# A change to a kernel

A Trainium2 kernel in Tile. Each change is traced through the code before it is run; then its result is given, and at the end why.

## The inputs

From the reference program:

~~~python
D_MODEL = 1024
BATCH = 1
SEQ = 1024
DEPTH = 2
HEAD_DIM = 64
BLOCK = 128
DIFF_HEADS = 6
DIFF_QK_DIM = HEAD_DIM // 2
DIFF_V_DIM = HEAD_DIM
DIFF_WIDTH = DIFF_HEADS * DIFF_V_DIM
GMLP_GROUPS = 4
GMLP_GROUP_DIM = 64
GMLP_WIDTH = GMLP_GROUPS * GMLP_GROUP_DIM
CHUNK = 128
SWA_HEADS = 6
SWA_KV_HEADS = 2
SWA_GROUP = SWA_HEADS // SWA_KV_HEADS
SWA_WIDTH = SWA_HEADS * HEAD_DIM
WINDOW = 128
MIX_WIDTH = DIFF_WIDTH + GMLP_WIDTH + SWA_WIDTH
IN_SIZES = (DIFF_HEADS * 2 * DIFF_QK_DIM, DIFF_HEADS * 2 * DIFF_QK_DIM, DIFF_WIDTH,
            GMLP_WIDTH, GMLP_WIDTH,
            SWA_WIDTH, SWA_KV_HEADS * HEAD_DIM, SWA_KV_HEADS * HEAD_DIM)
IN_WIDTH = 384 + 384 + 384 + 256 + 256 + 384 + 128 + 128
D_FF = ((-(-8 * D_MODEL // 3) + 255) // 256) * 256
PLE_DIM = 256
N_ATTN_HEADS = DIFF_HEADS + SWA_HEADS
ALIBI_MAX_EXP = 8.0
EPS = 1e-6
NEG_INF = -1e30
kernel_name = 'hybrid_parallel_group_encoder_block'
_drawn_inputs = setup_inputs
def setup_inputs(seed: int = 0) -> dict:
    key = jax.random.key(seed)
    ks = jax.random.split(key, 24)
    def nrm(k, shape, scale):
        return jax.random.normal(k, shape, jnp.float32) * scale
    def gain(k, shape):
        return 1.0 + 0.05 * jax.random.normal(k, shape, jnp.float32)
    L = DEPTH
    return {
        'x': nrm(ks[0], (BATCH, SEQ, D_MODEL), 1.0),
        'p': nrm(ks[1], (DEPTH, BATCH, SEQ, PLE_DIM), 1.0),
        'g_pre_mix': gain(ks[2], (L, D_MODEL)),
        'w_in': nrm(ks[3], (L, D_MODEL, IN_WIDTH), D_MODEL ** -0.5),
        'lam_q1': nrm(ks[4], (L, DIFF_QK_DIM), 0.1),
        'lam_k1': nrm(ks[5], (L, DIFF_QK_DIM), 0.1),
        'lam_q2': nrm(ks[6], (L, DIFF_QK_DIM), 0.1),
        'lam_k2': nrm(ks[7], (L, DIFF_QK_DIM), 0.1),
        'g_diff_sub': gain(ks[8], (L, DIFF_V_DIM)),
        'gmlp_ln_g': gain(ks[9], (L, GMLP_WIDTH)),
        'gmlp_ln_b': nrm(ks[10], (L, GMLP_WIDTH), 0.02),
        'w_spatial': nrm(ks[11], (L, GMLP_GROUPS, CHUNK, CHUNK), CHUNK ** -0.5),
        'b_spatial': gain(ks[12], (L, GMLP_GROUPS, CHUNK)),
        'swa_sinks': nrm(ks[13], (L, SWA_HEADS), 0.5),
        'w_out': nrm(ks[14], (L, MIX_WIDTH, D_MODEL), MIX_WIDTH ** -0.5),
        'g_post_mix': gain(ks[15], (L, D_MODEL)),
        'g_pre_ffn': gain(ks[16], (L, D_MODEL)),
        'w_ffn_in': nrm(ks[17], (L, D_MODEL, 2 * D_FF), D_MODEL ** -0.5),
        'w_ffn_out': nrm(ks[18], (L, D_FF, D_MODEL), D_FF ** -0.5),
        'g_post_ffn': gain(ks[19], (L, D_MODEL)),
        'w_ple_up': nrm(ks[20], (L, PLE_DIM, D_MODEL), PLE_DIM ** -0.5),
        'w_ple_gate': nrm(ks[21], (L, D_MODEL, D_MODEL), D_MODEL ** -0.5),
        'g_ple_gate': gain(ks[22], (L, D_MODEL)),
        'g_ple_post': gain(ks[23], (L, D_MODEL)),
    }
def setup_inputs(seed=0):
    import zlib
    import numpy as np
    out = dict(_drawn_inputs(seed))
    spreads = {}
    factors = {'lam_q2': 7.857, 'gmlp_ln_b': 5.204, 'swa_sinks': 5.932, 'g_ple_gate': 4.39}
    for name, (base, spread) in spreads.items():
        noise = np.random.default_rng([zlib.crc32(name.encode()), seed]).standard_normal(out[name].shape)
        drawn = base * np.exp(spread * noise) if base else spread * noise
        out[name] = __import__('jax').numpy.asarray(drawn.astype(out[name].dtype))
    for name, factor in factors.items():
        out[name] = (out[name] * factor).astype(out[name].dtype)
    return out
~~~

## The kernel

This version passes the check below. Parts that the changes do not touch are left out, as marked.

~~~python
import math
from contextlib import ExitStack
import numpy as np
import concourse.bass as bass
import concourse.tile as tile
from concourse import mybir
from concourse.masks import make_identity
from concourse._compat import with_exitstack
F32 = mybir.dt.float32
F32R = mybir.dt.float32r
F16 = mybir.dt.float16
BF16 = mybir.dt.bfloat16
I32 = mybir.dt.int32
AF = mybir.ActivationFunctionType
ALU = mybir.AluOpType
AX = mybir.AxisListType
P = 128
DM = 1024
S = 1024
NT = S // P
KT = DM // P
DEPTH = 2
HD = 64
DH = 6
SH = 6
GROUPS = 4
DFF = 2816
ND = DFF // P
PLE = 256
EPS = 1e-6
BIG = 1e32
HUGE = 3.0e38
C_AQ, C_AK, C_AV, C_BU, C_BV, C_CQ, C_CK, C_CV = 0, 384, 768, 1152, 1408, 1664, 2048, 2176
SLOPES = [float(np.exp2(np.float32(-8.0) * np.float32(k) / np.float32(12.0))) for k in range(1, 13)]
SWA_SLOPES, DIFF_SLOPES = SLOPES[:SH], SLOPES[SH:]
SCORE_BANKS = (0, 2)
PROJ_BANKS = (5, 6, 7)
AV_BANKS = (6, 7)
PT_BANKS = (4, 5)
FILL = "q03RrQ21"
FILL_FIRST = 5
STACK_AT = {11: (2,), 20: (3, 4, 5)}
WIDE_P = set(range(2, 28, 3)) | set(range(28, 38))
MIX_LAG = 3
GAINS_AT = 44
WO_AT = 37
BUFS = {"W": 6, "F": 2, "raw": 2, "A": 7, "P": 4, "PT": 3, "G": 2, "O": 3, "lay": 1}
# ... lines 48 to 55 left out
):
    nc = tc.nc
    sb = ctx.enter_context(tc.tile_pool(name="sb", bufs=1))
    psp = ctx.enter_context(tc.tile_pool(name="ps", bufs=1, space=bass.MemoryType.PSUM))
    drp = ctx.enter_context(tc.tile_pool(name="dr", bufs=1, space=bass.MemoryType.DRAM))
    uid = [0]
    def nm(s):
        uid[0] += 1
        return f"{s}_{uid[0]}"
    def new(tag, shape, dt=F32):
        return sb.tile(shape, dt, tag=tag, name=nm(tag), bufs=BUFS[tag])
    def stat(k):
        if spos[0] + k > 256:
            spos[0] = 0
        spos[0] += k
        return stats[:, spos[0] - k : spos[0]]
    banks = psp.tile([P, 8, 512], F32, name="banks")
    stamp, held = list(range(8)), set()
    def pick(starts, width, hold):
        ok = [i for i in starts if not held & set(range(i, i + width))]
        i = min(ok, key=lambda j: max(stamp[j : j + width]))
        for j in range(i, i + width):
            stamp[j] = max(stamp) + 1
            if hold:
                held.add(j)
        return i
    def pbank2(hold=False):
        i = pick(SCORE_BANKS, 2, hold)
        return banks[:, i : i + 2]
    def pbank(among=range(4, 8), hold=False):
        i = pick(among, 1, hold)
        b = banks[:, i]
        bank_of[id(b)] = (i, b)
        return b
    bank_of = {}
    def pfree(b):
        i = bank_of[id(b)][0]
        held.discard(i)
        stamp[i] = max(stamp) + 1
    def region(dt=F32):
        return new("A", [P, 4, 1024], dt)
    def rows_regions():
        a = [region(), region()]
        def row(t):
            return a[t // 4][:, t % 4]
        row.a = a
        return row
    def x_regions():
        x = [[region(F32R) for _ in range(2)] for _ in range(2)]
        return x, lambda t: (x[t // 4][0][:, t % 4], x[t // 4][1][:, t % 4])
    stats = sb.tile([P, 256], F32, name="stats")
    spos = [0]
    ident = sb.tile([P, P], F32, name="ident")
    make_identity(nc, ident)
    neghalf = sb.tile([P, 8], F32, name="neghalf")
    nc.vector.memset(neghalf, -0.5)
    dist = sb.tile([P, 1920], F16, name="dist")
    wtab = sb.tile([P, 384], BF16, name="wtab")
    qscale = sb.tile([P, 8], F32, name="qscale")
# ... lines 115 to 119 left out
    x1_d = [[drp.tile([P, DM], F32, name=f"x1_{l}_{t}") for t in range(NT)] for l in range(DEPTH)]
    x3_d = [[drp.tile([P, DM], F32, name=f"x3_{l}_{t}") for t in range(NT)] for l in range(DEPTH - 1)]
    e_d = [[drp.tile([P, DM], F32, name=f"e_{l}_{t}") for t in range(NT)] for l in range(DEPTH)]
    f_d = [[drp.tile([P, 2, 512], F32, name=f"f_{l}_{d}") for d in range(ND)] for l in range(DEPTH)]
    pre_d = [[drp.tile([P, 2, S], F32, name=f"pre_{l}_{b}") for b in range(6)] for l in range(DEPTH)]
    def x_src(l, t):
        return x[0, t * P : (t + 1) * P, :] if l == 0 else x3_d[l - 1][t]
    def split(hi, lo, src, eng):
        nc.scalar.activation(hi, src, AF.Copy)
        eng.tensor_tensor(lo, src, hi.bitcast(F32), op=ALU.subtract)
    def pair(tag):
        if tag in "WF":
            w = new(tag, [P, 2, 1024], F32R)
            return w[:, 0], w[:, 1]
        return new(tag, [P, 1024], F32R), new(tag, [P, 1024], F32R)
    def unit(tag, pieces, eng=nc.vector, r=None, w=None):
        r = new("raw", [P, 1024]) if r is None else r
        for view, src in pieces(r):
            nc.sync.dma_start(view, src)
        w = pair(tag) if w is None else w
        split(w[0], w[1], r, eng)
        return w
    def cols_unit(tag, w, c0, eng=nc.vector):
        return unit(tag, lambda r: [(r.rearrange("p (k c) -> p k c", c=P),
                                     w[:, c0 : c0 + P].rearrange("(k p) c -> p k c", p=P))], eng)
    def rows_unit(tag, w, k, eng=nc.vector, r=None, to=None):
        return unit(tag, lambda r: [(r, w[k * P : (k + 1) * P, :])], eng, r, to)
    def rstd(ss, k, n):
        v = stat(k)
        nc.vector.tensor_scalar(v, ss, 1.0 / n, EPS, op0=ALU.mult, op1=ALU.add)
        r = stat(k)
        nc.gpsimd.tensor_tensor(r, v, neghalf[:, :k], op=ALU.pow)
        return r
    def norm(dst, src, junk, g):
        ss = stat(1)
        nc.scalar.activation(junk, src, AF.Square, accum_out=ss)
        r = rstd(ss, 1, DM)
        nc.vector.scalar_tensor_tensor(dst, src, r, g, op0=ALU.mult, op1=ALU.mult)
    def transposes(src, hf):
        pt = pbank()
        for j in range(4):
            c = (hf * 4 + j) * P
            nc.tensor.transpose(pt[:, j * P : (j + 1) * P], src[:, c : c + P], ident)
        return pt
    def to_X(src, dst):
        for hf in range(2):
            pt = transposes(src, hf)
            hi = dst[0][:, hf * 512 : (hf + 1) * 512]
            nc.scalar.activation(hi, pt, AF.Copy)
            nc.vector.tensor_tensor(dst[1][:, hf * 512 : (hf + 1) * 512], pt, hi.bitcast(F32), op=ALU.subtract)
    def gain(tag, g, l, t=None):
        t = new(tag, [P, DM]) if t is None else t
        nc.sync.dma_start(t, g[l : l + 1, :].to_broadcast([P, DM]))
        return t
    def rows_step(ps, x, units, k, halves=(0, 1)):
        for a, b in ((0, 0), (0, 1), (1, 0)):
            for hf in halves:
                nc.tensor.matmul(ps[:, hf], x[a][:, k * P : (k + 1) * P], units[k][b][:, hf * 512 : (hf + 1) * 512],
                                 start=(k == 0 and a == 0 and b == 0), stop=(k == len(units) - 1 and a == 1))
    def rows_mm(units, x):
        done = {}
        def get(t):
            if t not in done:
                done[t] = pbank2()
                for k in range(len(units)):
                    rows_step(done[t], x(t), units, k)
            return done[t]
        return get
    def cols_mm(po, w, half):
        for k in range(KT):
            for a, b in ((0, 0), (0, 1), (1, 0)):
                nc.tensor.matmul(po, w[a][:, k * P : (k + 1) * P],
                                 X[half][b][:, :, k * P : (k + 1) * P],
                                 start=(k == 0 and a == 0 and b == 0), stop=(k == KT - 1 and a == 1))
    def ple_prep(l, tags):
        pT = [pair("P") for _ in range(2)]
        for hf in range(2):
# ... lines 197 to 210 left out
    def ple_up(l, t, wup, pT, tag):
        ev = new(tag, [P, 2, 512])
        for hf in range(2):
            pe = pbank()
            for k in range(2):
                for a, b in ((0, 0), (0, 1), (1, 0)):
                    nc.tensor.matmul(pe, pT[k][a][:, t * P : (t + 1) * P], wup[k][b][:, hf * 512 : (hf + 1) * 512],
                                     start=(k == 0 and a == 0 and b == 0), stop=(k == 1 and a == 1))
            nc.scalar.activation(ev[:, hf], pe, AF.Copy)
        nc.sync.dma_start(e_d[l][t], ev)
    def load_wb(l, k):
        win = w_in[l]
        rows = slice(k * P, (k + 1) * P)
        return unit("W" if k < 6 else "F", lambda r: [
            (r[:, 0:384], win[rows, C_AV : C_AV + 384]),
            (r[:, 384:512], win[rows, C_CV : C_CV + 128]),
            (r[:, 512:1024], win[rows, C_BU : C_BU + 512])])
    T = rows_regions()
# ... lines 229 to 249 left out
    for l in range(DEPTH):
        lam_init = 0.8 - 0.6 * math.exp(-0.3 * l)
        win = w_in[l]
        lay = sb.tile([P, 288], F32, tag="lay", name=nm("lay"), bufs=BUFS["lay"])
# ... lines 254 to 275 left out
        nc.sync.dma_start(lng, gmlp_ln_g[l : l + 1, :].to_broadcast([P, 256]))
        nc.sync.dma_start(lnb, gmlp_ln_b[l : l + 1, :].to_broadcast([P, 256]))
        pw = pbank()
        for g in range(GROUPS):
            nc.tensor.transpose(pw[:, g * P : (g + 1) * P], wsr[:, g * P : (g + 1) * P], ident)
        nc.scalar.activation(wsT, pw, AF.Copy)
        wb = wb if l == 0 else []
        while len(wb) < KT:
            wb.append(load_wb(l, len(wb)))
        bmm = rows_mm(wb, xt)
        V = region()
        def vt(t, c0, n):
            c0 += (t % 2) * 512
            return V[:, t // 2, c0 : c0 + n]
        for t in range(NT):
            ps = bmm(t)
            nc.scalar.activation(vt(t, 0, 512), ps[:, 0], AF.Copy)
            nc.scalar.activation(T(t)[:, 384:640], ps[:, 1, 0:256], AF.Copy)
            bs, mv = stat(6), stat(2)
            nc.vector.bn_stats(bs, ps[:, 1, 256:512])
            nc.vector.bn_aggr(mv, bs)
            r = rstd_var(nc, stat, neghalf, mv[:, 1:2])
            vn = T(t)[:, 640:896]
            nc.vector.tensor_scalar(vn, ps[:, 1, 256:512], mv[:, 0:1], r, op0=ALU.subtract, op1=ALU.mult)
            nc.vector.tensor_tensor(vn, vn, lng, op=ALU.mult)
            nc.vector.tensor_tensor(vn, vn, lnb, op=ALU.add)
        def proj_qk(j, qk, tag):
            w = cols_unit(tag, win, (C_AQ, C_AK)[qk] + j * P)
            for hf in range(2):
                ps = pbank(PROJ_BANKS)
                cols_mm(ps, w, hf)
                st = new("G", [P, 2, 512], F32R)
                hi, lo = st[:, 0], st[:, 1]
                if qk == 0:
                    sc = qscale[:, j : j + 1]
                    nc.scalar.activation(hi, ps, AF.Copy, scale=sc)
                    nc.vector.scalar_tensor_tensor(lo, ps, sc, hi.bitcast(F32), op0=ALU.mult, op1=ALU.subtract)
                else:
                    nc.scalar.activation(hi, ps, AF.Copy)
                    nc.vector.tensor_tensor(lo, ps, hi.bitcast(F32), op=ALU.subtract)
                nc.sync.dma_start(pre_d[l][2 * j + qk][:, :, hf * 512 : (hf + 1) * 512], st.bitcast(F32))
                yield
        def c_view(t, b):
            return T(t)[:, 640 + P * b : 768 + P * b]
        ck = []
        def proj_c(b):
            if b < 3:
                def pieces(r):
                    rv = r.rearrange("p (k c) -> p k c", c=P)
                    return [(rv[:, :, 64 * g : 64 * g + 64],
                             win[:, C_CQ + 64 * (b + 3 * g) : C_CQ + 64 * (b + 3 * g) + 64]
                             .rearrange("(k p) c -> p k c", p=P)) for g in range(2)]
                w = unit("F", pieces, nc.vector)
            else:
                w = cols_unit("F", win, C_CK)
            for hf in range(2):
                ps = pbank(PROJ_BANKS)
                cols_mm(ps, w, hf)
                if b < 3:
                    nc.scalar.activation(T.a[hf][:, :, 640 + P * b : 768 + P * b],
                                         ps.rearrange("p (t c) -> p t c", c=P),
                                         AF.Copy, scale=qscale[:, 4 + b : 5 + b])
                else:
                    if hf == 0:
                        ck.append(new("W", [P, 2, S])[:, 0])
                    nc.scalar.activation(ck[0][:, hf * 512 : (hf + 1) * 512], ps, AF.Copy)
                yield
        def swa(t, b):
            k0, k1 = max(0, t - 1), min(NT, t + 2)
# ... lines 345 to 356 left out
            for g in range(2):
# ... lines 358 to 360 left out
                nc.vector.tensor_tensor_reduce(pg, sc[:, :n], wtab[:, off : off + n], SWA_SLOPES[h],
                                               nsink[:, h : h + 1], ALU.add, ALU.min, nmx[:, g : g + 1])
                nc.scalar.activation(pg, pg, AF.Exp, bias=nmx[:, g : g + 1], scale=-1.0, accum_out=ssum[:, g : g + 1])
            es = stat(2)
            nc.vector.tensor_tensor(es, nmx, sinks[:, b : b + 4 : 3], op=ALU.add)
            nc.scalar.activation(es, es, AF.Exp)
            yield
            po = pbank(AV_BANKS, hold=True)
            for g in range(2):
                pt = pbank(PT_BANKS)
                for j in range(nk):
                    nc.tensor.transpose(pt[:, j * P : (j + 1) * P], pr[:, g, j * P : (j + 1) * P], ident)
                pT_ = new("PT", [P, 512])
                nc.scalar.activation(pT_[:, :n], pt[:, :n], AF.Copy)
                for j in range(nk):
                    nc.tensor.matmul(po[64 * g : 64 * g + 64, 0:P],
                                     vt(k0 + j, 384 + 64 * g, 64), pT_[:, j * P : (j + 1) * P],
                                     start=(j == 0), stop=(j == nk - 1))
            nc.vector.tensor_tensor(ssum, ssum, es, op=ALU.add)
            rd = stat(2)
            nc.vector.reciprocal(rd, ssum)
            oT = new("O", [P, P])
            nc.scalar.activation(oT, po[:, 0:P], AF.Copy)
            pb = po[:, 256:384]
            nc.tensor.transpose(pb, oT, ident)
            nc.vector.tensor_tensor(c_view(t, b).rearrange("p (g d) -> p g d", g=2), pb.rearrange("p (g d) -> p g d", g=2),
                                    rd.unsqueeze(2).to_broadcast([P, 2, 64]), op=ALU.mult)
            pfree(po)
            yield
        late = []
        def stack(h, c):
            if h >= 4:
                if c == 0:
                    late.append(region(F32R))
                dst = late[-1][:, 2 * c : 2 * c + 2]
            else:
                dst = new("W", [P, 2, S], F32R)
            b0 = (h % 2) * 64 + c * 32
            for qk in range(2):
                base = pre_d[l][2 * (h // 2) + qk][b0 : b0 + 32]
                for i2 in range(2):
                    src = bass.AP(base.tensor, base.offset + (0 if qk == 0 else S * i2),
                                  [[S if qk == 0 else 0, 2], [2 * S, 32], [1, S]])
                    nc.sync.dma_start(dst[64 * i2 : 64 * i2 + 64, qk].bitcast(F32), src)
            return dst
        def diff(h, t, slots, i):
            nmx, s = stat(2), stat(2)
            if i not in WIDE_P:
                pr = [new("P", [P, 1024]) for _ in range(2)]
            else:
                pw = new("W", [P, 2, 1024])
                pr = [pw[:, 0], pw[:, 1]]
            for c in range(2):
# ... lines 414 to 418 left out
                nc.vector.tensor_tensor_reduce(pc, sc.rearrange("p a b -> p (a b)"),
                                               dist[:, 896 - 128 * t : 1920 - 128 * t], DIFF_SLOPES[h], HUGE,
                                               ALU.add, ALU.min, nmx[:, c : c + 1])
                nc.scalar.activation(pc, pc, AF.Exp, bias=nmx[:, c : c + 1], scale=-1.0, accum_out=s[:, c : c + 1])
            yield
            r = stat(2)
            nc.vector.reciprocal(r, s)
            cc = stat(1)
            nc.vector.tensor_scalar(cc, r[:, 1:2], s[:, 0:1], nlam, op0=ALU.mult, op1=ALU.mult)
            if i % 2:
                nc.gpsimd.tensor_scalar(pr[1], pr[1], cc, 1.0, op0=ALU.mult, op1=ALU.mult)
                nc.gpsimd.tensor_tensor(pr[0], pr[0], pr[1], op=ALU.add)
            else:
                nc.vector.scalar_tensor_tensor(pr[0], pr[1], cc, pr[0], op0=ALU.mult, op1=ALU.add)
            po = pbank(AV_BANKS, hold=True)
            for hf in range(2):
                pt = pbank(PT_BANKS)
                for j in range(4):
                    c0 = (hf * 4 + j) * P
                    nc.tensor.transpose(pt[:, j * P : (j + 1) * P], pr[0][:, c0 : c0 + P], ident)
                pT_ = new("PT", [P, 512])
                nc.scalar.activation(pT_, pt, AF.Copy)
                for j in range(4):
                    kt = hf * 4 + j
# ... lines 443 to 445 left out
            oT = new("O", [P, P])
            (nc.scalar.copy if i > 40 else nc.vector.tensor_copy)(oT, po[:, 0:P])
            pb = po[:, 256:384]
            nc.tensor.transpose(pb, oT, ident)
            y = T(t)[:, 64 * h : 64 * h + 64]
            if i < 32:
                nc.scalar.activation(y, pb[:, 0:64], AF.Copy, scale=r[:, 0:1])
            else:
                nc.vector.tensor_scalar(y, pb[:, 0:64], r[:, 0:1], None, op0=ALU.mult)
            nc.vector.scalar_tensor_tensor(y, pb[:, 64:128], r[:, 0:1], y, op0=ALU.mult, op1=ALU.add)
            pfree(po)
            yield
        def diff_norm(t):
            ya = T(t)[:, 0:384].rearrange("p (h d) -> p h d", d=64)
            sq = new("PT", [P, 512])
            sv = sq[:, :384].rearrange("p (h d) -> p h d", d=64)
            nc.scalar.activation(sv, ya, AF.Square)
            ss = stat(6)
            nc.vector.tensor_reduce(ss, sv, axis=AX.X, op=ALU.add)
            r = rstd(ss, 6, 64)
            nc.vector.tensor_tensor(sv, ya, r.unsqueeze(2).to_broadcast([P, 6, 64]), op=ALU.mult)
            nc.vector.tensor_tensor(ya, sv, gsub.unsqueeze(1).to_broadcast([P, 6, 64]), op=ALU.mult)
        wo, yT = [], []
        omm = rows_mm(wo, lambda t: (yT[0][:, t % 2 * 2], yT[0][:, t % 2 * 2 + 1]))
        HT1, HT2, B = [], [], {}
        def low(out, v, hi):
            nc.vector.tensor_tensor(out, v, hi.bitcast(F32), op=ALU.subtract)
        def bview(i):
            if i not in B:
                B[i] = region(F32R).rearrange("p (a h) c -> p a (h c)", a=2)
            return [B[i][:, a].rearrange("p (k s c) -> p s k c", k=4, c=P) for a in range(2)]
        def quarter(r, h):
            return r[:, h * 512 : (h + 1) * 512].rearrange("p (k c) -> p k c", c=P)
        def operand(i, s, x, y=None, op=None, eng=nc.vector):
            hi, lo = [v[:, s] for v in bview(i)]
            v = x
            if y is not None:
                v = new("PT", [P, 512]).rearrange("p (k c) -> p k c", c=P)
                eng.tensor_tensor(v, x, y, op=op)
            nc.scalar.activation(hi, v, AF.Copy)
            low(lo, v, hi)
        def first_operands(s):
            b11, b21 = quarter(HT1[0][:, s], 0), quarter(HT1[0][:, s], 1)
            operand(2, s, b11)
            operand(4, s, b21, b11, ALU.subtract, nc.gpsimd)
        def slice_operands(s):
            b11, b22 = quarter(HT1[0][:, s], 0), quarter(HT2[s], 1)
            operand(5, s, b22)
            operand(1, s, b11, b22, ALU.add, nc.vector if s == 3 else nc.gpsimd)
        def sums(s):
            operand(3, s, quarter(HT2[s], 0), quarter(HT2[s], 1), ALU.subtract)
            (nc.vector if s == 3 else nc.gpsimd).tensor_tensor(HT2[s], HT1[0][:, s], HT2[s], op=ALU.add)
        def last_operands():
            for i in (6, 7):
                for s in range(4):
                    operand(i, s, quarter(HT2[s], i - 6))
        def load_wo(n):
            for _ in range(min(n, KT - len(wo))):
                k = len(wo)
                if k < 5:
                    wo.append(rows_unit("F" if k < 2 else "W", w_out[l], k, nc.gpsimd))
                else:
                    wo.append(unit("W", lambda r: [(r[64 * g : 64 * g + 64],
                                                       w_out[l, 640 + 64 * (k - 5) + 192 * g :
                                                             704 + 64 * (k - 5) + 192 * g, :]) for g in range(2)], nc.gpsimd))
        def mix_out(t):
            load_wo(KT)
            diff_norm(t)
            yield
            if t == 0:
                yT.append(region(F32R))
            to_X(T(t), (yT[0][:, t % 2 * 2], yT[0][:, t % 2 * 2 + 1]))
            yield
            ps = omm(t)
            norm(T(t), ps.rearrange("p a b -> p (a b)"), T(t), gpm)
            xr = new("P" if t < 4 else "raw", [P, DM])
            nc.sync.dma_start(xr, x_src(l, t))
            nc.gpsimd.tensor_tensor(T(t), T(t), xr, op=ALU.add)
            nc.sync.dma_start(x1_d[l][t], T(t))
            norm(T(t), T(t), xr, gpf)
            yield
            if t == 0:
                HT1.append(region())
            if t >= 4:
                HT2.append(new("P", [P, DM]))
            if t == 7:
                for s in range(3):
                    sums(s)
            h = HT1[0][:, t] if t < 4 else HT2[t - 4]
            for hf in range(2):
                nc.scalar.activation(h[:, hf * 512 : (hf + 1) * 512], transposes(T(t), hf), AF.Copy)
            if t >= 4:
                first_operands(t - 4)
                slice_operands(t - 4)
            if t == 7:
                sums(3)
                last_operands()
            yield
        mix_step = skew(mix_out, NT, (2, 1, 0, -1))
        def chain(gens):
            for g in gens:
                yield from g
        def gmlp():
            for g in range(GROUPS):
                for hf in range(2):
                    pv = pbank()[:, 0:256].rearrange("p (t c) -> p t c", c=64)
                    nc.tensor.matmul(pv, wsT[:, g * P : (g + 1) * P], T.a[hf][:, :, 640 + 64 * g : 704 + 64 * g],
                                     start=True, stop=True)
                    ub = T.a[hf][:, :, 384 + 64 * g : 448 + 64 * g]
                    nc.vector.scalar_tensor_tensor(ub, pv, bsp[:, g : g + 1], ub, op0=ALU.add, op1=ALU.mult)
            yield
        for _ in chain((proj_qk(0, 0, "W"), proj_qk(0, 1, "W"), gmlp())):
            pass
        slots = {h: [stack(h, 0), stack(h, 1)] for h in range(2)}
        fill = chain([(proj_c(int(c)) if c in "0123" else proj_qk(1 + "qrQR".index(c) // 2, "qrQR".index(c) % 2, "F"))
                      for c in FILL])
        for _ in range(FILL_FIRST):
            next(fill)
        seq = [(h, t) for h in (0, 1, 2, 3) for t in range(NT)]
        seq += [(h, t) for t in range(NT) for h in (4, 5)]
        pend, spend = [], []
        ns, nf = 0, FILL_FIRST
        for i in range(len(seq) + 2):
            if i < len(seq):
# ... lines 570 to 572 left out
                if i == GAINS_AT:
                    gpm = gain("G", g_post_mix, l)
                    gpf = gain("G", g_pre_ffn, l)
                g = diff(h, t, slots[h], i)
                next(g)
                pend.append((g, h, t))
                if i >= WO_AT:
                    load_wo(1)
                while nf < min(16, FILL_FIRST + 0.558 * (i + 1)):
                    next(fill)
                    nf += 1
                while ns < min(24, 0.629 * (i - 5)):
                    sg = swa(ns % 8, [int(f) for f in FILL if f in "012"][ns // 8])
                    next(sg)
                    spend.append(sg)
                    ns += 1
            while len(spend) > (1 if ns < 24 else 0):
                next(spend.pop(0))
            while pend and (len(pend) > 1 or i >= len(seq) + (len(pend) < 2)):
                g, h, t = pend.pop(0)
                next(g)
                if h == 5 and t >= MIX_LAG:
                    next(mix_step, None)
                if i >= len(seq):
                    break
        for _ in mix_step:
            pass
        wfi, wfo = w_ffn_in[l], w_ffn_out[l]
        def ffn_weights(d):
            R = new("F", [P, 2, 2, 512])
            for j in range(2):
                nc.sync.dma_start(R[:, j].rearrange("p h (k c) -> p (h k) c", c=P),
                                  wfi[:, j * DFF + d * P : j * DFF + (d + 1) * P].rearrange("(k p) c -> p k c", p=P))
            Sa, Sd, S1 = new("G", [P, 2, 512]), new("G", [P, 2, 512]), new("PT", [P, 512])
            H4, L4, M4 = [new("W", [P, 4, 512], F32R) for _ in range(3)]
            M2 = new("raw", [P, 2, 512], F32R)
            nc.gpsimd.tensor_tensor(Sa, R[:, :, 0], R[:, :, 1], op=ALU.add)
            nc.scalar.activation(H4[:, 0:2], Sa, AF.Copy)
            nc.scalar.activation(M4[:, 3], R[:, 1, 1], AF.Copy)
            nc.scalar.activation(M4[:, 2], R[:, 0, 0], AF.Copy)
            nc.gpsimd.tensor_tensor(S1, R[:, 0, 0], R[:, 1, 1], op=ALU.add)
            nc.gpsimd.tensor_tensor(Sd, R[:, 0], R[:, 1], op=ALU.subtract)
            nc.scalar.activation(M4[:, 1], S1, AF.Copy)
            nc.scalar.activation(H4[:, 2:4], Sd, AF.Copy)
            low(L4[:, 0:2], Sa, H4[:, 0:2])
            low(M2[:, 1], R[:, 1, 1], M4[:, 3])
            low(M2[:, 0], R[:, 0, 0], M4[:, 2])
            low(M4[:, 0], S1, M4[:, 1])
            low(L4[:, 2:4], Sd, H4[:, 2:4])
            return {1: (M4[:, 1], M4[:, 0]), 2: (H4[:, 1], L4[:, 1]), 3: (M4[:, 2], M2[:, 0]), 4: (M4[:, 3], M2[:, 1]),
                    5: (H4[:, 0], L4[:, 0]), 6: (H4[:, 2], L4[:, 2]), 7: (H4[:, 3], L4[:, 3])}
        def product(w, i):
            bank = pbank(range(8), hold=True)
            for k in range(4):
                for a, b in ((0, 0), (0, 1), (1, 0)):
                    nc.tensor.matmul(bank, w[i][a][:, k * P : (k + 1) * P], B[i][:, b, k * 512 : (k + 1) * 512],
                                     start=k == 0 and a + b == 0, stop=k == 3 and a == 1)
            return bank
        def ffn_in(d):
            w = ffn_weights(d)
            g, u = new("P", [P, 2, 512]), new("P", [P, 2, 512])
            m2 = product(w, 2)
            nc.scalar.activation(u[:, 0], m2, AF.Copy)
            pfree(m2)
            m4 = product(w, 4)
            m1 = product(w, 1)
            nc.scalar.activation(g[:, 0], m1, AF.Copy)
            pfree(m1)
            nc.gpsimd.tensor_tensor(u[:, 1], g[:, 0], u[:, 0], op=ALU.subtract)
            m3 = product(w, 3)
            nc.vector.tensor_tensor(g[:, 0], m4, g[:, 0], op=ALU.add)
            nc.vector.tensor_tensor(u[:, 0], m4, u[:, 0], op=ALU.add)
            pfree(m4)
            nc.scalar.activation(g[:, 1], m3, AF.Copy)
            pfree(m3)
            nc.gpsimd.tensor_tensor(u[:, 1], u[:, 1], g[:, 1], op=ALU.add)
            m5 = product(w, 5)
            nc.vector.tensor_tensor(g[:, 0], g[:, 0], m5, op=ALU.subtract)
            nc.vector.tensor_tensor(g[:, 1], m5, g[:, 1], op=ALU.add)
            pfree(m5)
            nc.scalar.activation(g[:, 1], g[:, 1], AF.Silu)
            m6 = product(w, 6)
            nc.vector.tensor_tensor(u[:, 1], u[:, 1], m6, op=ALU.subtract)
            pfree(m6)
            nc.vector.tensor_tensor(g[:, 1], g[:, 1], u[:, 1], op=ALU.mult)
            m7 = product(w, 7)
            nc.vector.tensor_tensor(g[:, 0], m7, g[:, 0], op=ALU.add)
            pfree(m7)
            nc.scalar.activation(g[:, 0], g[:, 0], AF.Silu)
            nc.vector.tensor_tensor(g[:, 0], g[:, 0], u[:, 0], op=ALU.mult)
            nc.sync.dma_start(f_d[l][d], g)
        for d in range(ND):
            ffn_in(d)
        T = rows_regions()
        for c in range(ND // 2):
            if l > 0:
                if c == 1:
                    up = ple_prep(l, "GG")
                if 2 <= c < 2 + NT:
                    ple_up(l, c - 2, *up, "G")
            ds = (2 * c, 2 * c + 1)
            fs = [unit("FW"[c % 2], lambda r: [(r, f_d[l][d].rearrange("p a c -> p (a c)"))]) for d in ds]
            ws = [rows_unit("W", wfo, d) for d in ds]
            for t in range(NT):
                for hf in range(2):
                    po = pbank(range(8))
                    for i in range(2):
                        for a, b in ((0, 0), (0, 1), (1, 0)):
                            nc.tensor.matmul(po, fs[i][a][:, t * P : (t + 1) * P], ws[i][b][:, hf * 512 : (hf + 1) * 512],
                                             start=(i == 0 and a == 0 and b == 0), stop=(i == 1 and a == 1))
                    acc = T(t)[:, hf * 512 : (hf + 1) * 512]
                    if c == 0:
                        nc.scalar.activation(acc, po, AF.Copy)
                    else:
                        nc.vector.tensor_tensor(acc, po, acc, op=ALU.add)
        X, xt = x_regions()
        gv = region()
        gpo = gain("G", g_post_ffn, l)
        gpg = gain("G", g_ple_gate, l)
        gpp = gain(None, g_ple_post, l, gv[:, 0])
        gnx = gain(None, g_pre_mix, l + 1, gv[:, 1]) if l + 1 < DEPTH else None
        wg = [rows_unit("W" if k < 6 else "F", w_ple_gate[l], k, nc.gpsimd) for k in range(KT)]
        gmm = rows_mm(wg, xt)
        def ple_tail(t):
            e, eg, y = gv[:, 1], new("G", [P, DM]), new("P", [P, DM])
            nc.sync.dma_start(e, e_d[l][t])
            nc.gpsimd.tensor_tensor(eg, e, gpp, op=ALU.mult)
            ps = pbank2()
            ss = stat(2)
            for hf in range(2):
                cols = slice(hf * 512, (hf + 1) * 512)
                for k in range(KT):
                    rows_step(ps, xt(t), wg, k, (hf,))
                sg, junk = new("PT", [P, 512]), new("PT", [P, 512])
                nc.scalar.activation(sg, ps[:, hf], AF.Sigmoid)
                nc.vector.tensor_tensor(junk, sg, e[:, cols], op=ALU.mult)
                nc.scalar.activation(junk, junk, AF.Square, accum_out=ss[:, hf : hf + 1])
                nc.vector.tensor_tensor(y[:, cols], sg, eg[:, cols], op=ALU.mult)
            sm = stat(1)
            nc.vector.tensor_tensor(sm, ss[:, 0:1], ss[:, 1:2], op=ALU.add)
            r = rstd(sm, 1, DM)
            for hf in range(2):
                cols = slice(hf * 512, (hf + 1) * 512)
                nc.vector.scalar_tensor_tensor(y[:, cols], y[:, cols], r, T(t)[:, cols], op0=ALU.mult, op1=ALU.add)
                nc.sync.dma_start(out[0, t * P : (t + 1) * P, cols], y[:, cols])
        def ple(t):
            junk = new("PT", [P, DM], BF16)
            norm(T(t), T(t), junk, gpo)
            xr = gv[:, 2]
            nc.sync.dma_start(xr, x1_d[l][t])
            nc.gpsimd.tensor_tensor(T(t), T(t), xr, op=ALU.add)
            h1 = new("P", [P, DM])
            norm(h1, T(t), h1, gpg)
            yield
            to_X(h1, xt(t))
            yield
            if l + 1 == DEPTH and t + 1 == NT:
                ple_tail(t)
                yield
                yield
            ps = gmm(t)
            sg = new("P", [P, DM])
            nc.scalar.activation(sg, ps.rearrange("p a b -> p (a b)"), AF.Sigmoid)
            er = gv[:, 3]
            nc.sync.dma_start(er, e_d[l][t])
            nc.vector.tensor_tensor(sg, sg, er, op=ALU.mult)
            norm(sg, sg, er, gpp)
            nc.vector.tensor_tensor(T(t), T(t), sg, op=ALU.add)
            if l + 1 < DEPTH:
                nc.sync.dma_start(x3_d[l][t], T(t))
                h2 = new("P", [P, DM])
                norm(h2, T(t), h2, gnx)
            else:
                nc.sync.dma_start(out[0, t * P : (t + 1) * P, :], T(t))
            yield
            if l + 1 < DEPTH:
                to_X(h2, xt(t))
            yield
        for _ in skew(ple, NT, (2, 1, 0, -1)):
            pass
def skew(fn, n, leads):
    gens = [fn(i) for i in range(n)]
    for s in range(-max(leads), n - min(leads)):
        for d in leads:
            if 0 <= s + d < n:
                next(gens[s + d])
        yield
def rstd_var(nc, stat, neghalf, var):
    v = stat(1)
    nc.vector.tensor_scalar(v, var, EPS, None, op0=ALU.add)
    r = stat(1)
    nc.gpsimd.tensor_tensor(r, v, neghalf[:, :1], op=ALU.pow)
    return r
_INS = ["x", "p", "g_pre_mix", "w_in", "lam_q1", "lam_k1", "lam_q2", "lam_k2", "g_diff_sub",
        "gmlp_ln_g", "gmlp_ln_b", "w_spatial", "b_spatial", "swa_sinks", "w_out", "g_post_mix",
        "g_pre_ffn", "w_ffn_in", "w_ffn_out", "g_post_ffn", "w_ple_up", "w_ple_gate",
        "g_ple_gate", "g_ple_post"]
_OUTS = [((1, 1024, 1024), "float32")]
def kernel(**inputs):
# ... lines 772 to 778 left out
    for name in _INS:
        a = _np.ascontiguousarray(inputs[name])
        arrays[f"in_{name}_dram"] = a
        args.append(nc.dram_tensor(f"in_{name}_dram", a.shape, _mybir.dt.from_np(a.dtype), kind="ExternalInput").ap())
    for i, (shape, dtype) in enumerate(_OUTS):
        dt = _mybir.dt.from_np(_np.dtype(dtype))
        args.append(nc.dram_tensor(f"out_{i}_dram", shape, dt, kind="ExternalOutput").ap())
# ... lines 786 to 791 left out
~~~

## The check

Each version is built for the chip and then run in the instruction-level simulator with its race detector on. The run must end, and the outputs must be finite and agree with the reference within bounds. A version can fail by a data race, a semaphore race, a deadlock, NaN or inf, wrong values, a read of memory that it has not written, or a refusal by the build. The simulator fills memory that was never written with NaN and refuses most reads of bytes that still belong to an earlier tile. Tile gives a tile its slot at its first write; tiles of one tag take their slots in the order in which the code first writes them, while other ready work may be reordered; a deadlock over slots is found when the kernel is built.

## Change 1, to the kernel above

~~~diff
--- before.py
+++ after.py
@@ -467,7 +467,7 @@
             nc.vector.tensor_tensor(ya, sv, gsub.unsqueeze(1).to_broadcast([P, 6, 64]), op=ALU.mult)
         wo, yT = [], []
         omm = rows_mm(wo, lambda t: (yT[0][:, t % 2 * 2], yT[0][:, t % 2 * 2 + 1]))
-        HT1, HT2, B = [], [], {}
+        B = {}
         def low(out, v, hi):
             nc.vector.tensor_tensor(out, v, hi.bitcast(F32), op=ALU.subtract)
         def bview(i):
@@ -476,29 +476,24 @@
             return [B[i][:, a].rearrange("p (k s c) -> p s k c", k=4, c=P) for a in range(2)]
         def quarter(r, h):
             return r[:, h * 512 : (h + 1) * 512].rearrange("p (k c) -> p k c", c=P)
-        def operand(i, s, x, y=None, op=None, eng=nc.vector):
-            hi, lo = [v[:, s] for v in bview(i)]
-            v = x
-            if y is not None:
-                v = new("PT", [P, 512]).rearrange("p (k c) -> p k c", c=P)
-                eng.tensor_tensor(v, x, y, op=op)
+        def operand(i, s, v):
+            hi, lo = [b[:, s] for b in bview(i)]
             nc.scalar.activation(hi, v, AF.Copy)
             low(lo, v, hi)
-        def first_operands(s):
-            b11, b21 = quarter(HT1[0][:, s], 0), quarter(HT1[0][:, s], 1)
-            operand(2, s, b11)
-            operand(4, s, b21, b11, ALU.subtract, nc.gpsimd)
-        def slice_operands(s):
-            b11, b22 = quarter(HT1[0][:, s], 0), quarter(HT2[s], 1)
-            operand(5, s, b22)
-            operand(1, s, b11, b22, ALU.add, nc.vector if s == 3 else nc.gpsimd)
+        def wide_operand(i, half, h):
+            for s in (0, 2):
+                v = T.a[half][:, s : s + 2, h * 512 : (h + 1) * 512].rearrange("p s (k c) -> p s k c", c=P)
+                hi, lo = [b[:, s : s + 2] for b in bview(i)]
+                nc.scalar.activation(hi, v, AF.Copy)
+                low(lo, v, hi)
         def sums(s):
-            operand(3, s, quarter(HT2[s], 0), quarter(HT2[s], 1), ALU.subtract)
-            (nc.vector if s == 3 else nc.gpsimd).tensor_tensor(HT2[s], HT1[0][:, s], HT2[s], op=ALU.add)
-        def last_operands():
-            for i in (6, 7):
-                for s in range(4):
-                    operand(i, s, quarter(HT2[s], i - 6))
+            b11, b21, b12, b22 = (quarter(T(s), 0), quarter(T(s), 1), quarter(T(s + 4), 0), quarter(T(s + 4), 1))
+            t1 = new("PT", [P, 512]).rearrange("p (k c) -> p k c", c=P)
+            nc.vector.tensor_tensor(t1, b12, b11, op=ALU.subtract)
+            operand(5, s, t1)
+            nc.vector.tensor_tensor(b12, b22, b12, op=ALU.subtract)
+            nc.vector.tensor_tensor(b22, b22, t1, op=ALU.subtract)
+            nc.vector.tensor_tensor(b21, b22, b21, op=ALU.subtract)
         def load_wo(n):
             for _ in range(min(n, KT - len(wo))):
                 k = len(wo)
@@ -516,30 +511,31 @@
                 yT.append(region(F32R))
             to_X(T(t), (yT[0][:, t % 2 * 2], yT[0][:, t % 2 * 2 + 1]))
             yield
+            xr = new("P", [P, DM])
+            nc.sync.dma_start(xr, x_src(l, t))
             ps = omm(t)
             norm(T(t), ps.rearrange("p a b -> p (a b)"), T(t), gpm)
-            xr = new("P" if t < 4 else "raw", [P, DM])
-            nc.sync.dma_start(xr, x_src(l, t))
-            nc.gpsimd.tensor_tensor(T(t), T(t), xr, op=ALU.add)
+            nc.vector.tensor_tensor(T(t), T(t), xr, op=ALU.add)
             nc.sync.dma_start(x1_d[l][t], T(t))
-            norm(T(t), T(t), xr, gpf)
-            yield
-            if t == 0:
-                HT1.append(region())
+            norm(xr, T(t), new("PT", [P, DM], BF16), gpf)
+            yield
+            for hf in range(2):
+                pt = transposes(xr, hf)
+                v = pt.rearrange("p (k c) -> p k c", c=P)
+                if t < 4 and hf == 0:
+                    operand(1, t, v)
+                if 2 <= t < 4 and hf == 1:
+                    operand(2, t, v)
+                if t >= 4 and hf == 1:
+                    operand(3, t - 4, v)
+                nc.scalar.activation(T(t)[:, hf * 512 : (hf + 1) * 512], pt, AF.Copy)
+            if t == 2:
+                wide = T.a[0][:, 0:2, 512:1024].rearrange("p s (k c) -> p s k c", c=P)
+                hi, lo = [b[:, 0:2] for b in bview(2)]
+                nc.scalar.activation(hi, wide, AF.Copy)
+                low(lo, wide, hi)
             if t >= 4:
-                HT2.append(new("P", [P, DM]))
-            if t == 7:
-                for s in range(3):
-                    sums(s)
-            h = HT1[0][:, t] if t < 4 else HT2[t - 4]
-            for hf in range(2):
-                nc.scalar.activation(h[:, hf * 512 : (hf + 1) * 512], transposes(T(t), hf), AF.Copy)
-            if t >= 4:
-                first_operands(t - 4)
-                slice_operands(t - 4)
-            if t == 7:
-                sums(3)
-                last_operands()
+                sums(t - 4)
             yield
         mix_step = skew(mix_out, NT, (2, 1, 0, -1))
         def chain(gens):
@@ -595,32 +591,42 @@
                     next(mix_step, None)
                 if i >= len(seq):
                     break
+        wfi, wfo = w_ffn_in[l], w_ffn_out[l]
+        early = region(F32R)
+        ew = []
+        for d in range(2):
+            r = new("raw", [P, 1024])
+            nc.sync.dma_start(r.rearrange("p (k c) -> p k c", c=P),
+                              wfi[:, d * P : (d + 1) * P].rearrange("(k p) c -> p k c", p=P))
+            split(early[:, 2 * d], early[:, 2 * d + 1], r, nc.vector)
+            ew.append({i: [early[:, 2 * d + a, (i - 1) * 512 : i * 512] for a in range(2)] for i in (1, 2)})
         for _ in mix_step:
             pass
-        wfi, wfo = w_ffn_in[l], w_ffn_out[l]
         def ffn_weights(d):
             R = new("F", [P, 2, 2, 512])
             for j in range(2):
                 nc.sync.dma_start(R[:, j].rearrange("p h (k c) -> p (h k) c", c=P),
                                   wfi[:, j * DFF + d * P : j * DFF + (d + 1) * P].rearrange("(k p) c -> p k c", p=P))
-            Sa, Sd, S1 = new("G", [P, 2, 512]), new("G", [P, 2, 512]), new("PT", [P, 512])
-            H4, L4, M4 = [new("W", [P, 4, 512], F32R) for _ in range(3)]
-            M2 = new("raw", [P, 2, 512], F32R)
-            nc.gpsimd.tensor_tensor(Sa, R[:, :, 0], R[:, :, 1], op=ALU.add)
-            nc.scalar.activation(H4[:, 0:2], Sa, AF.Copy)
-            nc.scalar.activation(M4[:, 3], R[:, 1, 1], AF.Copy)
-            nc.scalar.activation(M4[:, 2], R[:, 0, 0], AF.Copy)
-            nc.gpsimd.tensor_tensor(S1, R[:, 0, 0], R[:, 1, 1], op=ALU.add)
-            nc.gpsimd.tensor_tensor(Sd, R[:, 0], R[:, 1], op=ALU.subtract)
-            nc.scalar.activation(M4[:, 1], S1, AF.Copy)
-            nc.scalar.activation(H4[:, 2:4], Sd, AF.Copy)
-            low(L4[:, 0:2], Sa, H4[:, 0:2])
-            low(M2[:, 1], R[:, 1, 1], M4[:, 3])
-            low(M2[:, 0], R[:, 0, 0], M4[:, 2])
-            low(M4[:, 0], S1, M4[:, 1])
-            low(L4[:, 2:4], Sd, H4[:, 2:4])
-            return {1: (M4[:, 1], M4[:, 0]), 2: (H4[:, 1], L4[:, 1]), 3: (M4[:, 2], M2[:, 0]), 4: (M4[:, 3], M2[:, 1]),
-                    5: (H4[:, 0], L4[:, 0]), 6: (H4[:, 2], L4[:, 2]), 7: (H4[:, 3], L4[:, 3])}
+            a11, a12, a21, a22 = R[:, 0, 0], R[:, 0, 1], R[:, 1, 0], R[:, 1, 1]
+            w = ew[d] if d < 2 else {}
+            if d >= 2:
+                W = new("W", [P, 2, 2, 512], F32R)
+                split(W[:, 0], W[:, 1], R[:, 0], nc.vector)
+                w = {i: [W[:, a, i - 1] for a in range(2)] for i in (1, 2)}
+            sums = [new("G", [P, 2, 512]) for _ in range(2)]
+            s1, s2, s3, s4 = sums[0][:, 0], sums[0][:, 1], sums[1][:, 0], sums[1][:, 1]
+            nc.vector.tensor_tensor(s1, a21, a22, op=ALU.add)
+            nc.vector.tensor_tensor(s2, s1, a11, op=ALU.subtract)
+            nc.vector.tensor_tensor(s4, a12, s2, op=ALU.subtract)
+            nc.vector.tensor_tensor(s3, a11, a21, op=ALU.subtract)
+            for v, ids in ((sums[1], (7, 3)), (sums[0], (5, 6))):
+                W = new("W", [P, 2, 2, 512], F32R)
+                split(W[:, 0], W[:, 1], v, nc.vector)
+                w.update({i: [W[:, a, n] for a in range(2)] for n, i in enumerate(ids)})
+            M = new("raw", [P, 2, 512], F32R)
+            split(M[:, 0], M[:, 1], a22, nc.vector)
+            w[4] = [M[:, a] for a in range(2)]
+            return w
         def product(w, i):
             bank = pbank(range(8), hold=True)
             for k in range(4):
@@ -629,40 +635,56 @@
                                      start=k == 0 and a + b == 0, stop=k == 3 and a == 1)
             return bank
         def ffn_in(d):
-            w = ffn_weights(d)
+            w = ew[d] if d < 2 else ffn_weights(d)
             g, u = new("P", [P, 2, 512]), new("P", [P, 2, 512])
-            m2 = product(w, 2)
-            nc.scalar.activation(u[:, 0], m2, AF.Copy)
-            pfree(m2)
-            m4 = product(w, 4)
-            m1 = product(w, 1)
-            nc.scalar.activation(g[:, 0], m1, AF.Copy)
-            pfree(m1)
-            nc.gpsimd.tensor_tensor(u[:, 1], g[:, 0], u[:, 0], op=ALU.subtract)
-            m3 = product(w, 3)
-            nc.vector.tensor_tensor(g[:, 0], m4, g[:, 0], op=ALU.add)
-            nc.vector.tensor_tensor(u[:, 0], m4, u[:, 0], op=ALU.add)
-            pfree(m4)
-            nc.scalar.activation(g[:, 1], m3, AF.Copy)
-            pfree(m3)
-            nc.gpsimd.tensor_tensor(u[:, 1], u[:, 1], g[:, 1], op=ALU.add)
-            m5 = product(w, 5)
-            nc.vector.tensor_tensor(g[:, 0], g[:, 0], m5, op=ALU.subtract)
-            nc.vector.tensor_tensor(g[:, 1], m5, g[:, 1], op=ALU.add)
-            pfree(m5)
+            p1 = product(w, 1)
+            nc.scalar.activation(u[:, 0], p1, AF.Copy)
+            pfree(p1)
+            p2 = product(w, 2)
+            nc.vector.tensor_tensor(g[:, 0], p2, u[:, 0], op=ALU.add)
+            pfree(p2)
+            nc.scalar.activation(g[:, 0], g[:, 0], AF.Silu)
+            yield
+            if d < 2:
+                w = ffn_weights(d)
+            p3 = product(w, 3)
+            yield
+            p5 = product(w, 5)
+            yield
+            p6 = product(w, 6)
+            nc.vector.tensor_tensor(u[:, 0], p6, u[:, 0], op=ALU.add)
+            pfree(p6)
+            nc.vector.tensor_tensor(g[:, 1], p5, u[:, 0], op=ALU.add)
+            nc.vector.tensor_tensor(g[:, 1], p3, g[:, 1], op=ALU.add)
+            pfree(p3)
             nc.scalar.activation(g[:, 1], g[:, 1], AF.Silu)
-            m6 = product(w, 6)
-            nc.vector.tensor_tensor(u[:, 1], u[:, 1], m6, op=ALU.subtract)
-            pfree(m6)
+            p7 = product(w, 7)
+            nc.vector.tensor_tensor(u[:, 0], p7, u[:, 0], op=ALU.add)
+            pfree(p7)
+            nc.vector.tensor_tensor(u[:, 1], p5, u[:, 0], op=ALU.add)
+            pfree(p5)
             nc.vector.tensor_tensor(g[:, 1], g[:, 1], u[:, 1], op=ALU.mult)
-            m7 = product(w, 7)
-            nc.vector.tensor_tensor(g[:, 0], m7, g[:, 0], op=ALU.add)
-            pfree(m7)
-            nc.scalar.activation(g[:, 0], g[:, 0], AF.Silu)
+            p4 = product(w, 4)
+            nc.vector.tensor_tensor(u[:, 0], u[:, 0], p4, op=ALU.subtract)
+            pfree(p4)
             nc.vector.tensor_tensor(g[:, 0], g[:, 0], u[:, 0], op=ALU.mult)
             nc.sync.dma_start(f_d[l][d], g)
-        for d in range(ND):
-            ffn_in(d)
+            yield
+        gens = [ffn_in(0), ffn_in(1)]
+        for g in gens:
+            next(g)
+        wide_operand(6, 1, 1)
+        for g in gens:
+            next(g)
+        wide_operand(7, 1, 0)
+        for g in gens:
+            next(g)
+        wide_operand(4, 0, 1)
+        for g in gens:
+            next(g)
+        for d in range(2, ND):
+            for _ in ffn_in(d):
+                pass
         T = rows_regions()
         for c in range(ND // 2):
             if l > 0:
~~~

### Trace

1. The diff, hunk by hunk.
 - Operand helpers: `HT1` and `HT2` go. `operand(i, s, v)` writes slice s of `B[i]`. `wide_operand` writes `B[i]` from `T.a[half]`. `sums(s)` takes one "PT" tile, writes B[5], and rewrites parts of T(s) and T(s+4).
 - `mix_out`: `xr` is always "P" and is loaded earlier, the norm junk is a BF16 "PT" tile, transposes read `xr`, and B[1], B[2], B[3] are written here with T(t) as the store of the transposed activations.
 - Before the mix drain: `early = region(F32R)` (tag "A") and two "raw" tiles, split into `ew`.
 - `ffn_weights`: one "F", two "G", two or three "W", one "raw".
 - `ffn_in` becomes a generator with a new product order. The driver interleaves d=0 and d=1 with `wide_operand(6,1,1)`, `(7,1,0)`, `(4,0,1)`.
 - `BUFS` is not altered: "A" stays 7, "P" 4, "PT" 3, "W" 6, "raw" 2, "G" 2, "F" 2.

2. Legality of new operands. `hi` in `wide_operand` is `[P, 2, 4, 128]` inside `[P, 2, 2048]`, and the source `T.a[half][:, s:s+2, h*512:(h+1)*512]` has the same shape. In `mix_out`, `operand(1, t, v)` reads PSUM from ScalarE, then `low` has one PSUM input and one SBUF input on VectorE. The Trainium skill allows VectorE at most one tensor input from PSUM, so this holds. The old gpsimd add of `xr` moves to VectorE with SBUF inputs only. No new gpsimd operand lies in PSUM.

3. Are the rows that the t==2 wide copy reads written first? `skew` has leads (2,1,0,-1), so phase 4 of t=0, 1, 2 occurs at s=1, 2, 3. Rows 0 and 1 of `T.a[0]`, columns 512:1024, are filled by the `AF.Copy` from `pt` at s=1 and s=2. The wide copy follows at s=3, and slices 2 and 3 of B[2] come from `operand(2, t, v)`. All four slices have a writer.

4. Does `sums` destroy something needed later? For s=0 it reads rows 0 and 4. t1 = b12−b11 goes to B[5], T(4) half 0 becomes b22−b12, T(4) half 1 becomes b22−t1, and T(0) half 1 becomes (b22−t1)−b21. B[2] already took b21 at t=2 or t=3, and B[3] took b22 from PSUM. The later wide reads want the new values: index 6 from half 1 of `T.a[1]`, 7 from half 0 of `T.a[1]`, 4 from half 1 of `T.a[0]`. Both T regions thus stay live until these wide reads.

5. Slots of "A" during the mix. The loop runs `mix_step` for t=3..7 at h==5, five steps, s=-2..2. At that point the tiles written are T.a[0], T.a[1], V, `late`, yT and B[1]: six. The four X regions ended with the projections. `early` takes the seventh. All diff generators have been issued before the drain, so V and `late` can be released once their reads end. B[2] (s=3) and B[3] (s=5) take those slots. Live now: T.a[0], T.a[1], yT, B[1], `early`, B[2], B[3], which is seven.

6. B[5] is first written in `sums(0)` at s=5, with seven live. Can yT be released without it? Its last reader is `omm(7)`, phase 3 of t=7 at s=7. While B[5] waits, t1 of `sums(0)` and t1 of `sums(1)` hold two of three "PT" slots. The remaining one serves the junk of t=6 and then that of t=7. `to_X(7)` and `omm(7)` need no tile held behind B[5]: the pending rewrites touch T(4), T(5) and rows 0 and 1, not T(7). So yT is released and B[5] gets its slot. No cycle here.

7. Slot for B[6]. Live after the drain: T.a[0], T.a[1], B[1], B[2], B[3], B[5], `early` = 7. The first `next(g)` of both generators issues `product(w, 1)` and `product(w, 2)`, which read `ew[d]` and B[1], B[2]. After both, `early` has no reader left: `ffn_weights(d)` supplies products 3 to 7 from "W" and "raw" tiles, and indices 1 and 2 are not multiplied again for d=0,1. `early` is released and `wide_operand(6, 1, 1)` gets its slot. Live: T.a[0], T.a[1], B[1], B[2], B[3], B[5], B[6] = 7.

8. Slot for B[7]. The second round issues product 3 only. Then `wide_operand(7, 1, 0)` makes `B[7] = region(F32R)`, an eighth tile. Which of the seven can go before its first write?
 - B[1], B[2], B[3], B[5], B[6]: read by `product` for every d up to ND−1 = 21, and each `ffn_in(d)` also multiplies by B[7] and B[4]. `ffn_in(0)` reaches `p7 = product(w, 7)` before d=2 begins.
 - T.a[1]: its last readers are the two passes of this same call, `nc.scalar.activation(hi, v, AF.Copy)` and `low(lo, v, hi)`. The activation with s=0 is itself the first write of B[7]. It cannot read until it has a destination slot.
 - T.a[0]: read by `wide_operand(4, 0, 1)`, whose first write is to B[4], a later tile of tag "A", so it does not get its slot ahead of B[7].
 Nothing can be released, so this is a closed cycle.

9. Could a removed tile or reuse open a slot? HT1 and yT no longer count, and the list above already omits them. The later `T = rows_regions()` only adds "A" tiles after the FFN loop. In the old code the final operands came from HT2 in tag "P", so T and HT1 could die and seven B tiles filled seven slots exactly. Here the sources of B[7] and B[4] sit in the same tag. Even with B[7] placed on T.a[1], B[4] would face T.a[0] plus six B tiles, again seven live, with T.a[0] as its own source. The count depends on no left-out line: every tile in it is created and read in printed code.

10. Remaining places, briefly. `product` banks: d=0 and d=1 hold p3 and p5, four banks of eight, and p6 takes a fifth, so `pick` finds one. "P": g and u of two generators make four, and the `xr` tiles are finished. "raw": two tiles for `ew`, read out before M. "W": two tiles per d for d<2 after the `wo` tiles end. None of these fails earlier.

11. Weighing. One fault stands: tag "A" has 7 slots, but the first write of B[7] needs an eighth while T.a[0], T.a[1] and five B tiles all wait on work behind it. It holds on every schedule, since no reorder releases a source before the write that consumes it, and the slot allocation meets it at build time in layer 0. No race or wrong value can be reached before that. The forecast is a deadlock over slots.

Verdict before the run: it deadlocks (chance of passing: 4 in 100).

### Result

The version deadlocked.

~~~text
DeadlockException: Deadlock detected!
Tile A_485_5222 (needed by I-5223, InstActivation from kernel.py::487) is waiting for a slot of tag 'A' of pool 'sb' (bufs=7); all of that tag's slots are held by A_1_183, A_2_184, A_433_4439, A_451_4707, A_458_4896, A_460_4902, A_472_5157.
Tile raw_493_5366 (needed by I-5367, InstActivation from kernel.py::128) is waiting for a slot of tag 'raw' of pool 'sb' (bufs=2); all of that tag's slots are held by raw_478_5177, raw_484_5207.
Tile F_505_5588 (needed by I-5589, InstDMACopy from kernel.py::608) is waiting for a slot of tag 'F' of pool 'sb' (bufs=2); all of that tag's slots are held by F_487_5348, F_496_5468.
Tile W_501_5483 (needed by I-5484, InstActivation from kernel.py::128) is waiting for a slot of tag 'W' of pool 'sb' (bufs=6); all of that tag's slots are held by W_476_5171, W_482_5201, W_488_5351, W_491_5360, W_497_5471, W_500_5480.
If the tiles on a line above must be live at the same time, raise bufs= for their tag or give some of them another tag.
  line 808, in kernel: with _tile.TileContext(nc, schedule_with_timeline_sim=True) as tc:
~~~

## Trying a fix

Step 8 found it. A_485_5222 is B[7], first written at line 487 by `wide_operand(7, 1, 0)`; A_1 and A_2 are T.a[0] and T.a[1], and A_433, A_451, A_458, A_460 and A_472 are B[1], B[2], B[3], B[5] and B[6].

~~~diff
--- before.py
+++ after.py
@@ -487,4 +487,11 @@
                 nc.scalar.activation(hi, v, AF.Copy)
                 low(lo, v, hi)
+        def own_operand(i, half, h):
+            v = T.a[half][:, :, h * 512 : (h + 1) * 512]
+            hi = T.a[half][:, :, (1 - h) * 512 : (2 - h) * 512].bitcast(F32R)
+            lo = v.bitcast(F32R)
+            nc.scalar.activation(hi, v, AF.Copy)
+            low(lo, v, hi)
+            B[i] = (hi, lo)
         def sums(s):
             b11, b21, b12, b22 = (quarter(T(s), 0), quarter(T(s), 1), quarter(T(s + 4), 0), quarter(T(s + 4), 1))
@@ -632,5 +639,6 @@
             for k in range(4):
                 for a, b in ((0, 0), (0, 1), (1, 0)):
-                    nc.tensor.matmul(bank, w[i][a][:, k * P : (k + 1) * P], B[i][:, b, k * 512 : (k + 1) * 512],
+                    rhs = B[i][b][:, :, k * P : (k + 1) * P] if i in (4, 7) else B[i][:, b, k * 512 : (k + 1) * 512]
+                    nc.tensor.matmul(bank, w[i][a][:, k * P : (k + 1) * P], rhs,
                                      start=k == 0 and a + b == 0, stop=k == 3 and a == 1)
             return bank
@@ -677,8 +685,8 @@
         for g in gens:
             next(g)
-        wide_operand(7, 1, 0)
+        own_operand(7, 1, 0)
         for g in gens:
             next(g)
-        wide_operand(4, 0, 1)
+        own_operand(4, 0, 1)
         for g in gens:
             next(g)
~~~

After B[6] is built, half 1 of T.a[1] is dead, and half 0 of T.a[0] is dead after `sums`. The high parts go there and the low parts replace their own sources, so B[7] and B[4] need no slot: two T regions and five B tiles make seven. The strided moving operand has the shape `cols_mm` already uses. The risks are the F32R view of an F32 tile and a numeric fault hidden so far; the seven products recount correctly. Chance of passing: 84 in 100.

The patched version was refused by the build.

~~~text
DOES NOT COMPILE: [INTERNAL_ERROR] [NCC_INLA001] Unhandled exception with message: === BIR verification failed ===
Reason: Instruction output is consumed by FP32r matmult I-5266 but is not rounded to FP32r
Instruction: I-222
Opcode: DMACopy
Instruction Source: (DMACopy: I-222)Source Kernel "kernel:"File "kernel.py",line 138
Output index: 0
Argument AP:
Access Pattern: [[4096,128],[1,1024]]
Offset: 2048
Memory Location: {A_2_184}@SB<0,7360>(128x16384)#Internal DebugInfo: <A_2_184||[128, 4, 1024]>
[cut]
~~~

### A second try, on top of the first

The slot deadlock no longer shows, but the first patch fell short: the build now refuses its storage choice. FP32r matmult I-5266 reads A_2_184, which is T.a[1] holding B[7], while I-222, a DMACopy at line 138, also writes it and is not rounded to FP32r. Its offset 2048 is row 2, full width. That is an early load into the same tile, and the refusal counts it although `own_operand` rewrites those bytes later. An F32R view at the last write therefore cannot qualify the tile; T.a[0] under B[4] is likely exposed alike. The report is cut after that. B[7] and B[4] need their own F32R regions. Their two sources are 8 KiB per partition each, so copying them to "W" tiles frees both T regions, and the five other B tiles plus these two fill seven slots.

~~~diff
--- before.py
+++ after.py
@@ -482,16 +482,14 @@
             low(lo, v, hi)
         def wide_operand(i, half, h):
+            x = T.a[half][:, :, h * 512 : (h + 1) * 512]
+            if i != 6:
+                parked = new("W", [P, 4, 512])
+                nc.vector.tensor_copy(parked, x)
+                x = parked
             for s in (0, 2):
-                v = T.a[half][:, s : s + 2, h * 512 : (h + 1) * 512].rearrange("p s (k c) -> p s k c", c=P)
+                v = x[:, s : s + 2].rearrange("p s (k c) -> p s k c", c=P)
                 hi, lo = [b[:, s : s + 2] for b in bview(i)]
                 nc.scalar.activation(hi, v, AF.Copy)
                 low(lo, v, hi)
-        def own_operand(i, half, h):
-            v = T.a[half][:, :, h * 512 : (h + 1) * 512]
-            hi = T.a[half][:, :, (1 - h) * 512 : (2 - h) * 512].bitcast(F32R)
-            lo = v.bitcast(F32R)
-            nc.scalar.activation(hi, v, AF.Copy)
-            low(lo, v, hi)
-            B[i] = (hi, lo)
         def sums(s):
             b11, b21, b12, b22 = (quarter(T(s), 0), quarter(T(s), 1), quarter(T(s + 4), 0), quarter(T(s + 4), 1))
@@ -639,6 +637,5 @@
             for k in range(4):
                 for a, b in ((0, 0), (0, 1), (1, 0)):
-                    rhs = B[i][b][:, :, k * P : (k + 1) * P] if i in (4, 7) else B[i][:, b, k * 512 : (k + 1) * 512]
-                    nc.tensor.matmul(bank, w[i][a][:, k * P : (k + 1) * P], rhs,
+                    nc.tensor.matmul(bank, w[i][a][:, k * P : (k + 1) * P], B[i][:, b, k * 512 : (k + 1) * 512],
                                      start=k == 0 and a + b == 0, stop=k == 3 and a == 1)
             return bank
@@ -685,8 +682,8 @@
         for g in gens:
             next(g)
-        own_operand(7, 1, 0)
+        wide_operand(7, 1, 0)
         for g in gens:
             next(g)
-        own_operand(4, 0, 1)
+        wide_operand(4, 0, 1)
         for g in gens:
             next(g)
~~~

B[6] still takes the slot of `early`. Each parked copy is the last reader of its T region, so B[7] and B[4] get those two slots without waiting on themselves. The first two `ffn_weights` calls use four "W" tiles and the parked copies two, six in all, and the copies end before d=2 needs theirs. Every matmul operand is again written as F32R. Left over are a race or a numeric fault that no run has reached yet. Chance of passing: 88 in 100.

The patched version passed the check.

The pass confirms that the "W" copies cure the slot fault and that the change's products are right within bounds; the patched version was not run on a chip. It gives up two "W" slots for a while and adds two VectorE copies. "Every matmul operand is again written as F32R" is false: `gmlp` multiplies F32 tiles. "The copies end before d=2 needs theirs" is not ensured: the code fixes only the order of first writes.

## Why change 1 failed

The deciding rule, a slot at first write and in code order within a tag with `bufs=7`, comes from the check's text and the message. Before the change these lines were safe because operands 6 and 7 were built from `HT2`, which lay in tag "P", so no B tile waited for a slot held by its own source.

The first try showed a second rule, which comes from its message: the build refuses an FP32r matmult on a tile that an earlier load from a kernel input filled without rounding to FP32r, even where later code rewrites those bytes. A source tile that was loaded as F32 from a kernel input therefore cannot be turned into an FP32r operand in place by a view. The patched version keeps `B[7]` and `B[4]` in regions declared F32R and copies only their F32 sources.

On a chip. The build stops while the instructions are being ordered, so no program exists and nothing reaches a chip.

The trace in hindsight. The forecast was right, and step 8 decided it. One count in step 5 is false: `stack` appends a new `late` region at c == 0 for h = 4 and again for h = 5, so the tiles written by then are T.a[0], T.a[1], V, two `late` regions, yT and B[1], seven and not six. `early` therefore does not find a free seventh slot but waits until V or a `late` region is released. All diff generators have been issued by then, so that wait ends, and the seven live tiles that step 5 names after B[3] still stand. Step 6's doubt over B[5] and yT and step 7's release of `early` are settled: B[5] and B[6] hold slots in the message. Step 9's further count for B[4], T.a[0] plus six B tiles, also recounts to seven; the patched version avoids it by reading a copy in "W". Step 10's other tags appear in the message only as waiters behind the "A" cycle. The count in step 8 rests on no left-out line.

To carry over. When operands are built late from source tiles of the same pool tag, count the live tiles at the first write of each new one. A source whose last read is that same write, or must follow it, cannot give up its slot for it; ways out are that another tile dies first, that the source is copied to another tag, that the source or the operand is given another tag, or that the tag gets another slot. Building the operand inside its source tile is no way out where an FP32r matmult would read a tile that an unrounded load from a kernel input also wrote.
